# A change to a kernel

A Trainium2 kernel in Tile. Each change is traced through the code before it is run; then its result is given, and at the end why.

## The inputs

From the reference program:

~~~python
D_MODEL = 1024
BATCH = 1
SEQ = 1024
DEPTH = 1
MLSTM_HEADS = 4
MLSTM_HEAD_DIM = D_MODEL // MLSTM_HEADS
MLSTM_WIDTH = MLSTM_HEADS * MLSTM_HEAD_DIM
MLSTM_CONV = 4
MLSTM_CHUNK = 128
ATTN_GROUPS = ((128, 1), (512, 4), (2048, 16))
ATTN_HEADS_PER_GROUP = 8
ATTN_HEAD_DIM = 64
ATTN_N_GROUPS = len(ATTN_GROUPS)
ATTN_HEADS = ATTN_N_GROUPS * ATTN_HEADS_PER_GROUP
ATTN_WIDTH = ATTN_HEADS * ATTN_HEAD_DIM
ATTN_OUT = ATTN_HEADS_PER_GROUP * ATTN_HEAD_DIM
ATTN_BLOCK = 128
N_BUCKETS = 32
MAX_DISTANCE = 2048
D_FF = -(-8 * D_MODEL // (3 * 256)) * 256
EPS = 1e-6
IN_SIZES = (MLSTM_WIDTH, MLSTM_WIDTH, MLSTM_WIDTH, 2 * MLSTM_HEADS, MLSTM_WIDTH,
            ATTN_WIDTH, ATTN_WIDTH, ATTN_WIDTH, 2 * D_MODEL)
IN_WIDTH = sum(IN_SIZES)
kernel_name = "hybrid_mlstm_dilated_swa_gated"
_drawn_inputs = setup_inputs
def setup_inputs(seed: int = 0) -> dict:
    key = jax.random.key(seed)
    ks = jax.random.split(key, 20)
    nrm = lambda k, shape, scale: jax.random.normal(k, shape, jnp.float32) * scale
    x = jax.random.normal(ks[0], (BATCH, SEQ, D_MODEL), jnp.float32)
    norm_mix_g = 1.0 + nrm(ks[1], (DEPTH, D_MODEL), 0.02)
    w_in = nrm(ks[2], (DEPTH, D_MODEL, IN_WIDTH), D_MODEL ** -0.5)
    ig_bias = nrm(ks[3], (DEPTH, MLSTM_HEADS), 0.1)
    fg_bias = jnp.linspace(3.0, 6.0, MLSTM_HEADS, dtype=jnp.float32)[None] + nrm(ks[4], (DEPTH, MLSTM_HEADS), 0.1)
    b_gate_if = jnp.concatenate([ig_bias, fg_bias], axis=-1)
    conv_w = nrm(ks[5], (DEPTH, MLSTM_CONV, 2 * MLSTM_WIDTH), MLSTM_CONV ** -0.5)
    conv_b = nrm(ks[6], (DEPTH, 2 * MLSTM_WIDTH), 0.02)
    mlstm_norm_g = 1.0 + nrm(ks[7], (DEPTH, MLSTM_WIDTH), 0.02)
    w_proj_a = nrm(ks[8], (DEPTH, MLSTM_WIDTH, D_MODEL), MLSTM_WIDTH ** -0.5)
    w_proj_b = nrm(ks[9], (DEPTH, ATTN_OUT, D_MODEL), ATTN_OUT ** -0.5)
    w_out = nrm(ks[10], (DEPTH, D_MODEL, D_MODEL), D_MODEL ** -0.5)
    norm_ffn_g = 1.0 + nrm(ks[11], (DEPTH, D_MODEL), 0.02)
    w_gate = nrm(ks[12], (DEPTH, D_MODEL, D_FF), D_MODEL ** -0.5)
    w_up = nrm(ks[13], (DEPTH, D_MODEL, D_FF), D_MODEL ** -0.5)
    w_down = nrm(ks[14], (DEPTH, D_FF, D_MODEL), D_FF ** -0.5)
    rel_bias = nrm(ks[15], (N_BUCKETS, ATTN_HEADS), 0.5)
    norm_final_g = 1.0 + nrm(ks[16], (D_MODEL,), 0.02)
    return {"x": x, "norm_mix_g": norm_mix_g, "w_in": w_in, "b_gate_if": b_gate_if,
            "conv_w": conv_w, "conv_b": conv_b, "mlstm_norm_g": mlstm_norm_g,
            "w_proj_a": w_proj_a, "w_proj_b": w_proj_b, "w_out": w_out,
            "norm_ffn_g": norm_ffn_g, "w_gate": w_gate, "w_up": w_up, "w_down": w_down,
            "rel_bias": rel_bias, "norm_final_g": norm_final_g}
def setup_inputs(seed=0):
    import zlib
    import numpy as np
    out = dict(_drawn_inputs(seed))
    spreads = {}
    factors = {'norm_mix_g': 4.859,
     'conv_b': 64.0,
     'mlstm_norm_g': 22.676,
     'norm_ffn_g': 10.653,
     'norm_final_g': 23.332}
    for name, (base, spread) in spreads.items():
        noise = np.random.default_rng([zlib.crc32(name.encode()), seed]).standard_normal(out[name].shape)
        drawn = base * np.exp(spread * noise) if base else spread * noise
        out[name] = __import__('jax').numpy.asarray(drawn.astype(out[name].dtype))
    for name, factor in factors.items():
        out[name] = (out[name] * factor).astype(out[name].dtype)
    return out
~~~

## The kernel

This version passes the check below. Parts that the changes do not touch are left out, as marked.

~~~python
import math
from contextlib import ExitStack
import numpy as np
import concourse.bass as bass
import concourse.tile as tile
from concourse import mybir
from concourse._compat import with_exitstack
F32 = mybir.dt.float32
F32R = mybir.dt.float32r
I32 = mybir.dt.int32
AF = mybir.ActivationFunctionType
ALU = mybir.AluOpType
AX = mybir.AxisListType
PSUM = bass.MemoryType.PSUM
DRAM = bass.MemoryType.DRAM
P = 128
S = 1024
D = 1024
NT = S // P
KD = D // P
D_FF = 2816
EPS = 1e-6
NEG = -1e30
C_QM, C_KM, C_VM, C_IF, C_O = 0, 1024, 2048, 3072, 3080
C_QA, C_KA, C_VA, C_GA, C_GB = 4104, 5640, 7176, 8712, 9736
NH = 4
DH = 256
DIL = (1, 4, 8)
def f(ap):
    return ap.bitcast(F32)
@with_exitstack
def layer_kernel(ctx, tc, x, norm_mix_g, w_in, b_gate_if, conv_w, conv_b, mlstm_norm_g,
                 w_proj_a, w_proj_b, w_out, norm_ffn_g, w_gate, w_up, w_down, rel_bias,
                 norm_final_g, cst, oh, out):
    nc = tc.nc
    ACT, DVE, POOL, PE, SP = nc.scalar, nc.vector, nc.gpsimd, nc.tensor, nc.sync
    cp = ctx.enter_context(tc.tile_pool(name="cp", bufs=1))
    sb = ctx.enter_context(tc.tile_pool(name="sb", bufs=1))
    ps = ctx.enter_context(tc.tile_pool(name="ps", bufs=1, space=PSUM))
    dr = ctx.enter_context(tc.tile_pool(name="dr", bufs=1, space=DRAM))
    SBT = dict(raw=2, whi=3, wlo=3, h=16, t=12, sm=2, u=4, e=2, c=6, s=3, pt=2, bias=1, num=1, st=2)
    PST = dict(mm=3, S=2, PT=2, PV=1)
    cnt = [0]
    def T(tag, shape, dt=F32):
        cnt[0] += 1
        return sb.tile(list(shape), dt, tag=tag, bufs=SBT[tag], name=f"{tag}{cnt[0]}")
    def PS(tag, shape=(P, 512)):
        cnt[0] += 1
        return ps.tile(list(shape), F32, tag=tag, bufs=PST[tag], name=f"p{tag}{cnt[0]}")
    def C(name, shape, dt=F32):
        return cp.tile(list(shape), dt, tag=name, name=name)
    def small(n):
        cnt[0] += 1
        return cp.tile([P, n], F32, tag="small", bufs=24, name=f"small{cnt[0]}")
    cs = C("cs", (P, 2, P))
    ident, dneg = cs[:, 0, :], cs[:, 1, :]
    ACT.dma_start(cs, cst[:, 0:2 * P].rearrange("p (a b) -> p a b", b=P))
    x_t = [T("t", (P, D)) for t in range(NT)]
    def load_x(t):
        SP.dma_start(x_t[t], x[t * P:(t + 1) * P, :])
    def param_cols(name, srcs):
        n = sum(k for k, _ in srcs)
        rows, cols = T("s", (n, P)), C(name, (P, n))
        r0 = 0
        for k, src in srcs:
            SP.dma_start(rows[r0:r0 + k, :], src)
            r0 += k
        pp = PS("PV")
        PE.transpose(pp[:, :n], rows, ident[:n, :n])
        DVE.tensor_copy(cols, pp[:, :n])
        return cols
    load_x(0)
    g_mix = param_cols("g_mix", [(8, norm_mix_g.rearrange("(k p) -> k p", p=P))])
    load_x(1)
    def raw_piece(src, r0, nk, c0, ncol, tag="raw"):
        raw = T(tag, (P, nk, ncol))
        with tc.high_priority():
            SP.dma_start(raw, src[r0:r0 + nk * P, c0:c0 + ncol].rearrange("(k p) c -> p k c", p=P))
        return raw
    def split(dh, dl, src):
        with tc.high_priority():
            ACT.activation(dh, src, AF.Copy)
            POOL.tensor_tensor(dl, src, f(dh), op=ALU.subtract)
# ... lines 84 to 86 left out
    def rsqrt(dst, src, tag):
        n = dst.shape[-1]
        seed = C(f"rq_s{tag}", (P, n), I32)
        DVE.tensor_scalar(seed, src.bitcast(I32), -0.5, float(0x5F3759DF), op0=ALU.mult, op1=ALU.add)
        y = seed.bitcast(F32)
        t1 = C(f"rq_t{tag}", (P, n))
        for i in range(3):
            DVE.tensor_tensor(t1, y, y, op=ALU.mult)
            DVE.scalar_tensor_tensor(t1, t1, -0.5, src, op0=ALU.mult, op1=ALU.mult)
            DVE.scalar_tensor_tensor(dst, t1, 1.5, y, op0=ALU.add, op1=ALU.mult)
            y = dst
# ... lines 98 to 100 left out
    def inv_rms(dst, ssq, tag):
        n = dst.shape[-1]
        v, t1 = small(n), small(n)
        ACT.activation(t1, ssq, AF.Sqrt, bias=eps_c, scale=1.0 / D)
        DVE.tensor_scalar(v, ssq, 1.0 / D, EPS, op0=ALU.mult, op1=ALU.add)
        DVE.reciprocal(dst, t1)
        DVE.tensor_tensor(t1, dst, dst, op=ALU.mult)
        DVE.scalar_tensor_tensor(t1, t1, -0.5, v, op0=ALU.mult, op1=ALU.mult)
        DVE.scalar_tensor_tensor(dst, t1, 1.5, dst, op0=ALU.add, op1=ALU.mult)
    def sum_sq(ssq, xt):
        ACT.activation(T("sm", (P, D)), xt, AF.Square, accum_out=ssq)
    def norm_hT(src, dst, gcol, hT, groups, tag):
        t0 = 0
        for gi, n in enumerate(groups):
# ... lines 115 to 118 left out
            for j in range(n):
                DVE.tensor_scalar(dst[t0 + j], src[t0 + j], r[:, j:j + 1], None, op0=ALU.mult)
            per = 4 // n
            for k0 in range(0, KD, per):
                pt = PS(("S", "PV", "PT", "S", "PT")[(k0 // per) % 5], (P, per, n * P))
                for k in range(per):
                    for j in range(n):
                        PE.transpose(pt[:, k, j * P:(j + 1) * P], dst[t0 + j][:, (k0 + k) * P:(k0 + k + 1) * P], ident)
                for k in range(per):
                    kk = k0 + k
                    hi, lo = (h_[:, t0 * P:(t0 + n) * P] for h_ in hT[kk])
                    ACT.activation(hi, pt[:, k, :], AF.Copy, scale=gcol[:, kk:kk + 1])
                    DVE.scalar_tensor_tensor(lo, pt[:, k, :], gcol[:, kk:kk + 1], f(hi), op0=ALU.mult, op1=ALU.subtract)
            t0 += n
    hT = [(T("h", (P, S), F32R), T("h", (P, S), F32R)) for _ in range(KD)]
    norm_hT(x_t, x_t, g_mix, hT, (2, 2, 4), "m")
    x_t = None
    def w_tiles(src, r0, K, c0):
        res = [(T("whi", (P, K, P), F32R), T("wlo", (P, K, P), F32R)) for _ in range(2)]
        for p in range(0, K, 4):
            raw = raw_piece(src, r0 + p * P, 4, c0, 256)
            for m in range(2):
                split(res[m][0][:, p:p + 4, :], res[m][1][:, p:p + 4, :], raw[:, :, m * P:(m + 1) * P])
        return res
    def gemm_w(src, r0, K, c0, mov, evac):
        wt = w_tiles(src, r0, K, c0)
        for m, n in ((m, n) for m in range(2) for n in range(2)):
            wh, wl = wt[m]
            p = PS("mm")
            sl = slice(n * 512, (n + 1) * 512)
            for k in range(K):
                mh, ml = mov[k]
                PE.matmul(p, wh[:, k, :], mh[:, sl], start=(k == 0), stop=False)
                PE.matmul(p, wh[:, k, :], ml[:, sl], start=False, stop=False)
                PE.matmul(p, wl[:, k, :], mh[:, sl], start=False, stop=(k == K - 1))
            evac(m, n, p)
    def gemm_h(src, r0, c0, ncol, K, stat, evac, raws=None, ts=range(NT), tags=(("whi", "wlo"),) * 2, quick=False):
        pieces = []
        for kp in range(0, K, 4):
# ... lines 158 to 176 left out
        def __init__(self, lo_eng):
            self.lo_eng, self.t = lo_eng, {}
        def alloc(self, tag, *names):
            for nme in names:
                for k2 in range(2):
                    self.t[nme, k2] = (T(tag, (P, 2, 512), F32R), T(tag, (P, 2, 512), F32R))
        def put(self, name, k, src):
            hi, lo = (t_[:, k % 2, :] for t_ in self.t[name, k // 2])
            ACT.activation(hi, src, AF.Copy)
            self.lo_eng(name).tensor_tensor(lo, src, f(hi), op=ALU.subtract)
        def get(self, name):
            return [tuple(t_[:, k % 2, :] for t_ in self.t[name, k // 2]) for k in range(4)]
    PRODS = (("P1", "A11", "B11"), ("P7", "S3", "T3"), ("P6", "S2", "T2"), ("P5", "S1", "T1"),
             ("P2", "A12", "B21"), ("P4", "A22", "T4"), ("P3", "S4", "B22"))
    def w7(src, c0, done):
        r0, r1 = raw_piece(src, 0, 4, c0, 256), raw_piece(src, 4 * P, 4, c0, 256)
        a11, a21, a12, a22 = r0[:, :, :P], r0[:, :, P:], r1[:, :, :P], r1[:, :, P:]
        sa, sb_ = T("sm", (P, 2, 4, P)), T("sm", (P, 2, 4, P))
        s1, s2, s3, s4 = sa[:, 0], sa[:, 1], sb_[:, 0], sb_[:, 1]
        DVE.tensor_tensor(s1, a21, a22, op=ALU.add)
        DVE.tensor_tensor(s2, s1, a11, op=ALU.subtract)
        DVE.tensor_tensor(s3, a11, a21, op=ALU.subtract)
        DVE.tensor_tensor(s4, a12, s2, op=ALU.subtract)
        return w_forms(dict(A11=a11, S2=s2, S3=s3, S1=s1, A12=a12, A22=a22, S4=s4),
                       [pr[1] for pr in PRODS if pr[1] not in done])
    def w_forms(full, names):
        ops = {}
        for i in range(0, len(names), 2):
            two = names[i:i + 2]
            wh, wl = (T(tg, (P, len(two), 4, P), F32R) for tg in ("whi", "wlo"))
            for j, nme in enumerate(two):
                split(wh[:, j], wl[:, j], full[nme])
                ops[nme] = (wh[:, j], wl[:, j])
        return ops
    def run_s(ops, name, B, bank, start):
        fa, fb = next(pr[1:] for pr in PRODS if pr[0] == name)
        wh, wl = ops[fa]
        for k in range(4):
            bh, bl = B[fb][k]
            PE.matmul(bank, wh[:, k, :], bh, start=start and k == 0, stop=False, skip_group_check=True)
            PE.matmul(bank, wh[:, k, :], bl, start=False, stop=False, skip_group_check=True)
            PE.matmul(bank, wl[:, k, :], bh, start=False, stop=k == 3, skip_group_check=True)
    def gemm_s_front(src, c0, B, evac, utag):
        raw = T("raw", (P, KD, P))
        SP.dma_start(raw, src[:, c0:c0 + P].rearrange("(k p) c -> p k c", p=P))
        ops = w_forms(dict(A11=raw[:, 0:4, :], A12=raw[:, 4:8, :]), ["A11", "A12"])
        ba, u1 = PS("mm"), T(utag, (P, 512))
        run_s(ops, "P1", B, ba, True)
        ACT.activation(u1, ba, AF.Copy)
        run_s(ops, "P2", B, ba, False)
        evac(0, 0, ba, None)
        return u1
    def gemm_s(src, c0, B, evac, bk=("mm",) * 4, u1=None):
        front = u1 is not None
        ops = w7(src, c0, ("A11", "A12") if front else ())
        ba, bc, u2, u3 = PS(bk[0]), PS(bk[1]), T("u", (P, 512)), T("u", (P, 512))
        if not front:
            run_s(ops, "P1", B, ba, True)
            u1 = T("u", (P, 512))
            with tc.high_priority():
                ACT.activation(u1, ba, AF.Copy)
        run_s(ops, "P7", B, bc, True)
        run_s(ops, "P6", B, ba, front)
        with tc.high_priority():
            if front:
                DVE.tensor_tensor(u2, u1, ba, op=ALU.add)
            else:
                ACT.activation(u2, ba, AF.Copy)
            DVE.tensor_tensor(u3, u2, bc, op=ALU.add)
        bd = PS(bk[2])
        run_s(ops, "P5", B, bd, True)
        evac(1, 1, bd, u3)
        if not front:
            bx = PS(bk[3])
            run_s(ops, "P2", B, bx, True)
            evac(0, 0, bx, u1)
        run_s(ops, "P4", B, bc, False)
        evac(1, 0, bc, u2)
        run_s(ops, "P3", B, bd, False)
        evac(0, 1, bd, u2)
    def natural(t):
        return slice(t * P, (t + 1) * P)
    RC = P // 8 + 7
    R_d = dr.tile([3, 8, RC, 384], F32, name="R_d", tag="R_d")
    def bias_rows():
        rb = C("rb", (33, 24))
        DVE.memset(rb, 1.0)
        SP.dma_start(rb[0:32, :], rel_bias)
        for g in range(3):
            oh_s = T("s", (33, 384))
            SP.dma_start(oh_s, oh[:, g * 384:(g + 1) * 384])
            pr = PS("PV")
            PE.matmul(pr[:8, :384], rb[:, g * 8:(g + 1) * 8], oh_s, start=True, stop=True)
            rs_ = T("s", (8, 384))
            ACT.activation(rs_, pr[:8, :384], AF.Copy)
            SP.dma_start(R_d[g], rs_[:, None, :].to_broadcast([8, RC, 384]))
    def perm_views(g, ap_nat, n):
        d = DIL[g]
        return ap_nat if d == 1 else ap_nat.rearrange("p (n r) -> p r n", r=d)
    def perm_dst(g, tile_, n):
        d = DIL[g]
        if d == 1:
            return tile_[:, n * 512:(n + 1) * 512]
        w = 512 // d
        return tile_.rearrange("p (r n) -> p r n", r=d)[:, :, n * w:(n + 1) * w]
    def nat_view(g, tile_, half):
        d = DIL[g]
        if d == 1:
            return tile_[:, half * 512:(half + 1) * 512]
        return tile_.rearrange("p (n r) -> p r n", r=d)[:, half * d // 2:(half + 1) * d // 2, :]
    def perm_cols(g, ap512):
        d = DIL[g]
        return ap512 if d == 1 else ap512.rearrange("p (r n) -> p r n", r=d // 2)
    def key_tokens(g):
        d = DIL[g]
        if d == 1:
            return natural
        per = S // d // P
        def tok(t):
            r, nb = divmod(t, per)
            return slice(r + d * nb * P, r + d * nb * P + d * (P - 1) + 1, d)
        return tok
    def key_blocks(g, qt):
        if g == 0:
            return [qt - 1, qt] if qt else [qt]
        if g == 1:
            return [qt - 1, qt] if qt % 2 else [qt]
        return [qt]
    nums_d = [[dr.tile([P, S], F32, name=f"num_d{g}{i}", tag=f"num_d{g}{i}") for i in range(4)] for g in range(3)]
    ml_d = dr.tile([2, 3, 8, S], F32, name="ml_d", tag="ml_d")
    c_d = dr.tile([3, 8, S], F32, name="c_d", tag="c_d")
    def h_stat(toks):
        return lambda k, t: (hT[k][0][:, toks(t)], hT[k][1][:, toks(t)])
    va_d = {(Pi, g): dr.tile([S, 256], F32, name=f"va_d{Pi}{g}", tag=f"va_d{Pi}{g}") for Pi in range(2) for g in range(3)}
    vm_d = [dr.tile([P, NT, DH], F32, name=f"vm_d{h}", tag=f"vm_d{h}") for h in range(NH)]
    ifp, bif = C("ifp", (P, NT, 8)), C("bif", (P, 8))
    def mlstm_v(h):
        vd = vm_d[h]
        nco = 264 if h == NH - 1 else 256
        st = [None]
        def ev_v(t, p):
            if t % 2 == 0:
                st[0] = T("u", (P, 2, DH))
            DVE.tensor_copy(st[0][:, t % 2, :], p[:, 0:DH])
            if h == NH - 1:
                DVE.tensor_tensor(ifp[:, t, :], p[:, DH:DH + 8], bif, op=ALU.add)
            if t % 2:
                SP.dma_start(vd[:, t - 1:t + 1, :], st[0])
        gemm_h(w_in, 0, C_VM + h * DH, nco, KD, h_stat(natural), ev_v, raw0 if h == NH - 1 else None,
               tags=(("whi", "wlo"), ("whi", "wlo") if h == NH - 1 else ("num", "sm")))
    def w7v(src, c0):
        def pieces(r0, cc, tag):
            if tag == "raw":
                raw = raw_piece(src, r0, 4, cc, 256)
                return [raw[:, 0:2, :], raw[:, 2:4, :]]
            return [raw_piece(src, r0 + 2 * P * i, 2, cc, 256, tag) for i in range(2)]
# ... lines 333 to 336 left out
        def form(src_):
            wh, wl = T("whi", (P, 4, 256), F32R), T("wlo", (P, 4, 256), F32R)
            for i in range(2):
                split(wh[:, 2 * i:2 * i + 2, :], wl[:, 2 * i:2 * i + 2, :], src_[i])
            return wh, wl
# ... lines 342 to 352 left out
    def gemm_sv(ops, stat, evac):
        prods = dict((n_, (a_, b_)) for n_, a_, b_ in PRODS)
        def banks(tag):
            return [PS(tg, (P, 2, 256)) for tg in ("mm", tag)]
        def run(name, bk, start):
            wh, wl = ops[prods[name][0]]
            for j in range(4):
                o = bk[j // 2][:, j % 2, :]
                for k in range(4):
                    sh, sl = stat(prods[name][1], k, j)
                    PE.matmul(o, sh, wh[:, k, :], start=start and j % 2 == 0 and k == 0, stop=False, skip_group_check=True)
                    PE.matmul(o, sh, wl[:, k, :], start=False, stop=False, skip_group_check=True)
                    PE.matmul(o, sl, wh[:, k, :], start=False, stop=k == 3, skip_group_check=True)
        def us():
            return [T(tg, (P, 2, 256)) for tg in ("s", "pt")]
        ba = banks("S")
        run("P1", ba, True)
        u1 = [T("e", (P, 2, 256)) for _ in range(2)]
        for i in range(2):
            ACT.activation(u1[i], ba[i], AF.Copy)
        bc = banks("S")
        run("P7", bc, True)
        run("P6", ba, False)
        u2 = us()
        u3 = [T("s", (P, 2, 256)), T("bias", (P, 2, 256))]
        for i in range(2):
            ACT.activation(u2[i], ba[i], AF.Copy)
            DVE.tensor_tensor(u3[i], u2[i], bc[i], op=ALU.add)
        bd = banks("PT")
        run("P5", bd, True)
        for i in range(2):
            evac(1, 1, i, bd[i], u3[i])
        bx = banks("PT")
        run("P2", bx, True)
        for i in range(2):
            evac(0, 0, i, bx[i], u1[i])
# ... lines 389 to 394 left out
    def v_stat(name, k, j):
        return tuple(t_[:, j * P:(j + 1) * P] for t_ in Bq[name][k])
    def attn_v(g):
        def ev(m, n, jp, p, add):
            t_ = T("u", (P, 2, 256))
            DVE.tensor_tensor(t_, p, add, op=ALU.add)
            r0 = (4 * n + 2 * jp) * P
            SP.dma_start(va_d[m, g][r0:r0 + 2 * P, :].rearrange("(j p) c -> p j c", p=P), t_)
        gemm_sv(w7v(w_in, C_VA + g * 512), v_stat, ev)
    def mlstm_v2(h):
        def ev(m, n, jp, p, add):
            t_ = T("u", (P, 2, DH))
            DVE.tensor_tensor(t_, p, add, op=ALU.add)
            SP.dma_start(vm_d[h + m][:, 4 * n + 2 * jp:4 * n + 2 * jp + 2, :], t_)
        gemm_sv(w7v(w_in, C_VM + h * DH), v_stat, ev)
    def attn_unit(c0, g, name):
        qd = dr.tile([2, P, S], F32, name=name, tag=name)
        def ev(m, n, p, add):
            t_ = T("e", (P, 512))
            d = DIL[g]
            with tc.high_priority():
                if d == 1:
                    DVE.tensor_tensor(t_, p, add, op=ALU.add)
                    SP.dma_start(qd[m, :, n * 512:(n + 1) * 512], t_)
                else:
                    tv = t_.rearrange("p (r n) -> p r n", r=d)
                    DVE.tensor_tensor(tv, perm_views(g, p, n), perm_views(g, add, n), op=ALU.add)
                    SP.dma_start(perm_dst(g, qd[m], n), tv)
        gemm_s(w_in, c0, Bq, ev)
        return qd
    def mlstm_unit(c0, name):
        qd = dr.tile([2, P, S], F32, name=name, tag=name)
        def ev(m, n, p, add):
            t_ = T("e", (P, 512))
            with tc.high_priority():
                DVE.tensor_tensor(t_, p, add, op=ALU.add)
                SP.dma_start(qd[m, :, n * 512:(n + 1) * 512], t_)
        gemm_s(w_in, c0, Bq, ev)
        return qd
    def attn_core(Pi, g, hp, qd, kd, nm, ll):
        h0 = 4 * Pi + 2 * hp
        bt = T("bias", (P, 2, 256))
        for a in range(2):
            SP.dma_start(bt[:, a, :], bass.AP(tensor=R_d.tensor, offset=R_d.offset + (g * 8 + h0 + a) * RC * 384 + 127,
                                              ap=[[384 - 8, P // 8], [384 - 1, 8], [1, 256]]))
        nq = 4 if g == 2 else 2
        pv = None
        num = T("num", (P, S))
        for q0 in range(0, NT, nq):
            if q0 % 4 == 0:
                kt0 = key_blocks(g, q0)[0]
                nk = q0 + 4 - kt0
                qT, kT, vt = T("c", (P, 512)), T("c", (P, nk * P)), T("c", (P, nk, P))
                SP.dma_start(qT, qd[hp, :, q0 * P:q0 * P + 512])
                SP.dma_start(kT, kd[hp, :, kt0 * P:(kt0 + nk) * P])
                d, vd = DIL[g], va_d[Pi, g][:, hp * P:(hp + 1) * P]
                if g == 0:
                    SP.dma_start(vt, vd[kt0 * P:(kt0 + nk) * P, :].rearrange("(b p) c -> p b c", p=P))
                elif g == 1:
                    for r in range(2):
                        SP.dma_start(vt[:, 2 * r:2 * r + 2, :], vd.rearrange("(b p d) c -> d p b c", d=d, p=P)[kt0 // 2 + r])
                else:
                    SP.dma_start(vt, vd.rearrange("(p d) c -> p d c", d=d)[:, kt0:kt0 + nk, :])
            blocks = [[(qt, b) for b in key_blocks(g, qt)] for qt in range(q0, q0 + nq)]
            width = sum(len(b) for b in blocks) * P
            sps = [PS("S") for _ in range(2)]
            o = 0
            for bl in blocks:
                qt, b0 = bl[0]
                w = len(bl) * P
                for a in range(2):
                    PE.matmul(sps[a][:, o:o + w], qT[a * 64:(a + 1) * 64, qt % 4 * P:(qt % 4 + 1) * P],
                              kT[a * 64:(a + 1) * 64, (b0 - kt0) * P:(b0 - kt0) * P + w], start=True, stop=True)
                o += w
            if q0 % 4 == 0:
                pv = PS("PV")
            pTs = []
            for a in range(2):
                c = h0 + a
                sp = sps[a]
                s = T("s", (P, 512))
                lens = [len(b) for b in blocks]
                if len(set(lens)) == 1:
                    w = lens[0] * P
                    sv = s[:, :width].rearrange("p (q w) -> p q w", w=w)
                    DVE.scalar_tensor_tensor(sv, sp[:, :width].rearrange("p (q w) -> p q w", w=w), 0.125,
                                             bt[:, a, None, 256 - w:].to_broadcast([P, nq, w]), op0=ALU.mult, op1=ALU.add)
                    DVE.tensor_reduce(nm[:, q0:q0 + nq, c:c + 1], sv, axis=AX.X, op=ALU.max, negate=True)
                else:
                    o = 0
                    for bl in blocks:
                        w = len(bl) * P
                        DVE.scalar_tensor_tensor(s[:, o:o + w], sp[:, o:o + w], 0.125, bt[:, a, 256 - w:], op0=ALU.mult, op1=ALU.add)
                        DVE.tensor_reduce(nm[:, bl[0][0], c:c + 1], s[:, o:o + w], axis=AX.X, op=ALU.max, negate=True)
                        o += w
                o = 0
                for bl in blocks:
                    qt, w = bl[0][0], len(bl) * P
                    ACT.activation(s[:, o:o + w], s[:, o:o + w], AF.Exp, bias=nm[:, qt, c:c + 1],
                                   accum_out=ll[:, qt, c:c + 1])
                    o += w
                tp = PS("PT")
                for i in range(width // P):
                    PE.transpose(tp[:, i * P:(i + 1) * P], s[:, i * P:(i + 1) * P], ident)
                pT = T("pt", (P, 512))
                DVE.tensor_copy(pT[:, :width], tp[:, :width])
                pTs.append(pT)
            i = 0
            for bl in blocks:
                o = (bl[0][0] % 4) * P
                for j, (qt, b) in enumerate(bl):
                    for a in range(2):
                        PE.matmul(pv[a * 64:(a + 1) * 64, o:o + P], vt[:, b - kt0, a * 64:(a + 1) * 64],
                                  pTs[a][:, i * P:(i + 1) * P], start=(j == 0), stop=(j == len(bl) - 1))
                    i += 1
            if (q0 + nq) % 4 == 0:
                half = (q0 + nq) // 4 - 1
                DVE.tensor_copy(nat_view(g, num, half), perm_cols(g, pv))
        SP.dma_start(nums_d[g][2 * Pi + hp], num)
    def attn_rows(g, nm, ll):
        d = DIL[g]
        w = 512 // d
        for i, src in enumerate((nm, ll)):
            rows = [T("s", (8, 512)) for _ in range(2)]
            for half in range(2):
                pr = PS("S")
                for j in range(4):
                    PE.transpose(pr[:8, j * P:(j + 1) * P], src[:, half * 4 + j, :], ident)
                if d == 1:
                    DVE.tensor_copy(rows[half], pr[:8, :])
                else:
                    pv_ = pr.rearrange("p (r n) -> p r n", r=d // 2)
                    for n in range(2):
                        dv = rows[n].rearrange("p (n r) -> p r n", r=d)
                        DVE.tensor_copy(dv[:, half * d // 2:(half + 1) * d // 2, :], pv_[:8, :, n * w:(n + 1) * w])
            for n in range(2):
                SP.dma_start(ml_d[i, g, :, n * 512:(n + 1) * 512], rows[n])
    def attn_combine():
        R1, R2 = C("cmb0", (P, 3, 64)), C("cmb1", (P, 3, 64))
        mn, den = T("pt", (P, 64)), T("pt", (P, 64))
        for i, R in enumerate((R1, R2)):
            SP.dma_start(R, bass.AP(tensor=ml_d.tensor, offset=ml_d.offset + i * 24 * S, ap=[[64, P], [8 * S, 3], [1, 64]]))
        DVE.tensor_tensor(mn, R1[:, 0, :], R1[:, 1, :], op=ALU.min)
        DVE.tensor_tensor(mn, mn, R1[:, 2, :], op=ALU.min)
        DVE.tensor_tensor(R1, mn[:, None, :].to_broadcast([P, 3, 64]), R1, op=ALU.subtract)
        ACT.activation(R1, R1, AF.Exp)
        DVE.tensor_tensor(R2, R1, R2, op=ALU.mult)
        DVE.tensor_tensor(den, R2[:, 0, :], R2[:, 1, :], op=ALU.add)
        DVE.tensor_tensor(den, den, R2[:, 2, :], op=ALU.add)
        DVE.reciprocal(den, den)
        DVE.tensor_tensor(R1, R1, den[:, None, :].to_broadcast([P, 3, 64]), op=ALU.mult)
        SP.dma_start(bass.AP(tensor=c_d.tensor, offset=c_d.offset, ap=[[64, P], [8 * S, 3], [1, 64]]), R1)
    yb_d = [dr.tile([P, S], F32, name=f"yb_d{i}", tag=f"yb_d{i}") for i in range(4)]
    def attn_sum(i):
        for n in range(2):
            sl = slice(n * 512, (n + 1) * 512)
            acc = None
            for g in range(3):
                cb, nu = T("c", (P, 512)), T("c", (P, 512))
                base = c_d[g, 2 * i]
                for a in range(2):
                    SP.dma_start(cb[a * 64:(a + 1) * 64, :],
                                 bass.AP(tensor=base.tensor, offset=base.offset + a * S + n * 512, ap=[[0, 64], [1, 512]]))
                SP.dma_start(nu, nums_d[g][i][:, sl])
                DVE.tensor_tensor(nu, cb, nu, op=ALU.mult)
                if g:
# ... lines 561 to 564 left out
    gt_d = dr.tile([24, P, S], F32, name="gt_d", tag="gt_d")
    G_A, G_B, G_O = 0, 8, 16
    gate_units = [(G_B + 2 * u, C_GB + u * 256) for u in range(4)] + [(G_O + 2 * u, C_O + u * 256) for u in range(4)] + \
        [(G_A + 2 * u, C_GA + u * 256) for u in range(4)]
    def gate_evac(i0):
        def ev(m, n, p, add):
            t_ = T("e", (P, 512))
            with tc.high_priority():
                DVE.tensor_tensor(t_, p, add, op=ALU.add)
                ACT.activation(t_, t_, AF.Tanh, scale=0.5)
                SP.dma_start(gt_d[i0 + m, :, n * 512:(n + 1) * 512], t_)
        return ev
    def load_gate(tag, i, n):
        t_ = T(tag, (P, 512))
        SP.dma_start(t_, gt_d[i, :, n * 512:(n + 1) * 512])
        return t_
# ... lines 581 to 584 left out
    g_ml, g_ffn, cb_ = C("g_ml", (P, KD)), pm_[:, 8:16], pm_[:, 16:32]
    DVE.tensor_scalar(g_ml, pm_[:, 0:8], 0.5, None, op0=ALU.mult)
    cw = pm_[:, 32:96].rearrange("p (j k) -> p k j", j=4)
    SP.dma_start(bif, bass.AP(tensor=b_gate_if.tensor, offset=b_gate_if.offset, ap=[[0, P], [1, 8]]))
    nm_d = dr.tile([NH, S], F32, name="nm_d", tag="nm_d")
    gates = {}
    def mlstm_gates():
        n = NT * NH
        ig, fg = ifp[:, :, 0:4], ifp[:, :, 4:8]
        def G(name):
            return C("g_" + name, (P, NT, NH))
        ezwq = T("s", (P, 4, NT, NH))
        e, z, w, q = (ezwq[:, i] for i in range(4))
        DVE.scalar_tensor_tensor(e, fg, -1.0, fg, op0=ALU.mult, op1=ALU.max)
        ACT.activation(e, e, AF.Exp, scale=-1.0)
        DVE.tensor_scalar(z, e, 2.0, None, op0=ALU.add)
        DVE.reciprocal(z, z)
        DVE.tensor_tensor(z, z, e, op=ALU.mult)
        DVE.tensor_tensor(w, z, z, op=ALU.mult)
        DVE.tensor_scalar(q, w, 1.0 / 19, None, op0=ALU.mult)
        for j in range(17, 1, -2):
            DVE.scalar_tensor_tensor(q, q, 1.0 / j, w, op0=ALU.add, op1=ALU.mult)
        DVE.scalar_tensor_tensor(q, q, 1.0, z, op0=ALU.add, op1=ALU.mult)
        DVE.tensor_scalar(q, q, -2.0, None, op0=ALU.mult)
        lf = G("lf")
        DVE.scalar_tensor_tensor(lf, fg, 0.0, q, op0=ALU.min, op1=ALU.add)
        c2 = T("s", (P, 2, P))
        SP.dma_start(c2, cst[:, 2 * P:].rearrange("p (a b) -> p a b", b=P))
        tri, ones = c2[:, 0, :], c2[:, 1, :]
        pb = PS("PV")
        lff = lf.rearrange("p i h -> p (i h)")
        PE.matmul(pb[:, 0:n], tri, lff, start=True, stop=True)
        PE.matmul(pb[:, n:2 * n], ones, lff, start=True, stop=True)
        b, tot, c = G("b"), G("tot"), G("c")
        DVE.tensor_copy(b.rearrange("p i h -> p (i h)"), pb[:, 0:n])
        DVE.tensor_copy(tot.rearrange("p i h -> p (i h)"), pb[:, n:2 * n])
        DVE.tensor_tensor(c, ig, b, op=ALU.subtract)
# ... lines 622 to 625 left out
        DVE.tensor_tensor_scan(cm, cT, cT, NEG, op0=ALU.max, op1=ALU.max)
# ... lines 627 to 640 left out
        SP.dma_start(bass.AP(tensor=nm_d.tensor, offset=nm_d.offset, ap=[[P, NT], [S, NH], [1, P]]), nT)
# ... lines 642 to 645 left out
        ACT.activation(em, em, AF.Exp, scale=-1.0)
        c1 = C("g_c1", (P, NT, NH))
        wi, wk, dec = C("g_wi", (P, NT, NH)), C("g_wk", (P, NT, NH)), C("g_dec", (P, NT // 2, NH))
        DVE.tensor_tensor(c1, c, tot, op=ALU.add)
# ... lines 650 to 660 left out
    ya_d = [dr.tile([P, S], F32, name=f"ya_d{k}", tag=f"ya_d{k}") for k in range(KD)]
    def conv_silu(qd, base, a):
        xr, y = T("c", (P, 2, 259)), T("c", (P, 2, 256))
        rd = qd.rearrange("m p s -> p m s")
# ... lines 665 to 676 left out
        DVE.scalar_tensor_tensor(y, th, 1.0, y, op0=ALU.add, op1=ALU.mult)
        return y
    def mlstm_core(h, qd, kd):
        em, c0, c1, wi, wk, dec = (gates[n_] for n_ in ("em", "c", "c1", "wi", "wk", "dec"))
        st8 = None
        for hf in range(2):
# ... lines 683 to 688 left out
            for aa in range(2):
# ... lines 690 to 695 left out
                def nbc(i):
                    return nb[:, (i % 4) * P:(i % 4 + 1) * P]
# ... lines 698 to 717 left out
                E = T("pt", (P, 384))
# ... lines 719 to 798 left out
        DVE.tensor_tensor(lo, t1s[k], f(hi), op=ALU.subtract)
    ORDER = "m0 a00 a01 r0 m1 a10 a11 r1 m2 a20 a21 r2 c m3 g0 s0 g1 s1 g2 s2 g3 s3 g8 g9 g10 g11".split()
# ... lines 801 to 805 left out
    def gate_unit(i):
        i0, c0 = gate_units[i]
        gemm_s(w_in, c0, Bq, gate_evac(i0))
    nm, ll = ([C(f"{n_}{g}", (P, NT, 8)) for g in range(3)] for n_ in ("nm", "ll"))
    def attn_pair(g, Pi):
        qd = attn_unit(C_QA + g * 512 + Pi * 256, g, f"qa_d{g}{Pi}")
        kd = attn_unit(C_KA + g * 512 + Pi * 256, g, f"ka_d{g}{Pi}")
        for hp in range(2):
            attn_core(Pi, g, hp, qd, kd, nm[g], ll[g])
    def mlstm_head(h):
        qd = mlstm_unit(C_QM + h * DH, f"qm_d{h}")
        kd = mlstm_unit(C_KM + h * DH, f"km_d{h}")
        gate_unit(4 + h)
        mlstm_core(h, qd, kd)
# ... lines 820 to 832 left out
    mB_d = dr.tile([KD, P, S], F32, name="mB_d", tag="mB_d")
    def load_split(src, tag):
        res = [(T(tag, (P, S), F32R), T(tag, (P, S), F32R)) for _ in src]
        for s_, (hi, lo) in zip(src, res):
            for n in range(2):
                t_, sl = T("c", (P, 512)), slice(n * 512, (n + 1) * 512)
                SP.dma_start(t_, s_[:, sl])
                split(hi[:, sl], lo[:, sl], t_)
        return res
    def merge_b():
        ybs = load_split(yb_d, "t")
        qa = forms_a()
        for u in range(4):
            def ev_z(m, n, p):
                t_ = load_gate("s" if m == 0 else "pt", G_B + 2 * u + m, n)
                DVE.scalar_tensor_tensor(t_, t_, 1.0, p, op0=ALU.add, op1=ALU.mult)
                SP.dma_start(mB_d[2 * u + m, :, n * 512:(n + 1) * 512], t_)
            gemm_w(w_proj_b, 0, 4, u * 256, ybs, ev_z)
        return qa
# ... lines 852 to 855 left out
        def put(kt, n, t_):
            if n == 0 or kt < 6:
                pr = T("h" if n == 0 else "t" if kt < 4 else "sm", (P, 2, 512), F32R)
                hi, lo = pr[:, 0], pr[:, 1]
            else:
                hi, lo = T("c", (P, 512), F32R), T("c", (P, 512), F32R)
            mg[kt][n] = (hi, lo)
            ACT.activation(hi, t_, AF.Copy)
            (DVE if kt > 5 or n == 0 else POOL).tensor_tensor(lo, t_, f(hi), op=ALU.subtract)
        def fetch(n):
            for kt in range(6):
                t_ = T(("st", "bias", "st", "num")[kt % 4], (P, 512))
                SP.dma_start(t_, mg_d[kt, :, n * 512:(n + 1) * 512])
                put(kt, n, t_)
# ... lines 870 to 893 left out
        def load(tg, k, n):
            t_ = T(tg, (P, 512))
            SP.dma_start(t_, ya_d[k][:, n * 512:(n + 1) * 512])
            return t_
# ... lines 898 to 908 left out
        def late():
            qa.alloc("t", "T4", "B22")
            t2 = qa.get("T2")
            for k in range(4):
                y21, y22, x2 = load("c", 4 + k, 0), load("c", 4 + k, 1), T("c", (P, 512))
                DVE.tensor_tensor(x2, f(t2[k][0]), f(t2[k][1]), op=ALU.add)
                DVE.tensor_tensor(y21, y21, x2, op=ALU.subtract)
                qa.put("T4", k, y21)
                qa.put("B22", k, y22)
        return qa, late
    mg_d = dr.tile([6, P, S], F32, name="mg_d", tag="mg_d")
    wo = []
    AB = ("mm", "mm", "S", "PT")
    qa, late = merge_b()
    mg = merge_a(qa, late)
    x1_d = dr.tile([S, D], F32, name="x1_d", tag="x1_d")
    act_d = dr.tile([512, S], F32, name="act_d", tag="act_d")
    f_d = [dr.tile([P, 512], F32, name=f"f_d{k}", tag=f"f_d{k}") for k in range(KD)]
# ... lines 927 to 932 left out
    def mg_stat(k, t):
        return tuple(t_[:, t % 4 * P:(t % 4 + 1) * P] for t_ in mg[k][t // 4])
# ... lines 935 to 937 left out
            def ev(t, p):
                sl = slice(u * 256, (u + 1) * 256)
                DVE.scalar_tensor_tensor(acc[t][:, sl], p, 0.5, acc[t][:, sl], op0=ALU.mult, op1=ALU.add)
# ... lines 941 to 985 left out
    NB = D_FF // 256
    NS = 9
    FORMS = ("B11", "T2", "B21", "T3", "T1", "T4", "B22")
    fm_d = [{nme: dr.tile([P, 512], F32, name=f"fm_d{b}{nme}", tag=f"fm_d{b}{nme}") for nme in FORMS} for b in range(NS)]
# ... lines 990 to 993 left out
        def ev_g(m, n, p, add):
            t_ = sil[m, n] = T("c", (P, 512))
            if add is not None:
                DVE.tensor_tensor(t_, p, add, op=ALU.add)
                p = t_
            ACT.activation(t_, p, AF.Silu)
        def ev_u(m, n, p, add):
            t_ = sil[m, n]
            if add is None:
                DVE.tensor_tensor(t_, t_, p, op=ALU.mult)
            else:
                xu = T("s", (P, 512))
                DVE.tensor_tensor(xu, p, add, op=ALU.add)
                DVE.tensor_tensor(t_, t_, xu, op=ALU.mult)
            if b >= NS:
                SP.dma_start(act_d[(2 * (b - NS) + m) * P:(2 * (b - NS) + m + 1) * P, n * 512:(n + 1) * 512], t_)
# ... lines 1010 to 1026 left out
    X = [[T("c", (P, 2, 256)) for _ in range(2)] for _ in range(2)]
    BK, nf = 3, [-1]
    DTAG = dict(B11="t", T2="h", B21="t", T3="t", T1="h", T4="h", B22="h")
    for B in range(NS // BK):
# ... lines 1031 to 1045 left out
        for cg in range(2):
            def wpiece(half, m, tags):
                c0 = cg * 512 + m * 256
                rows = w_down[B * BK * 256:(B + 1) * BK * 256, c0:c0 + 256].rearrange("(k i p) c -> i p k c", i=2, p=P)[half]
                res, k0 = [], 0
                for tg, nk in tags:
                    t_ = T(tg, (P, nk, 256))
                    SP.dma_start(t_, rows[:, k0:k0 + nk, :])
                    res.append((t_, slice(k0, k0 + nk)))
                    k0 += nk
                return res
# ... lines 1057 to 1060 left out
            def form(src_):
                wh, wl = T("whi", (P, BK, 256), F32R), T("wlo", (P, BK, 256), F32R)
                for t_, ks in src_:
                    split(wh[:, ks, :], wl[:, ks, :], t_)
                return wh, wl
# ... lines 1066 to 1069 left out
            DVE.tensor_tensor(a21_, a11_, a21_, op=ALU.subtract)
            allk = slice(0, BK)
            for nme, src_ in (("S2", [(s2, allk)]), ("A12", a12), ("S3", a21), ("S1", [(s1, allk)]), ("A22", a22)):
                ops[nme] = form(src_)
# ... lines 1074 to 1078 left out
            def banks():
                nb[0] += 1
                return [PS(tg, (P, 2, 256)) for tg in ("mm", ("S", "PT")[nb[0] % 2])]
            def run(nme, af, bk, start):
                wh, wl = ops[af]
                for j in range(4):
                    o = bk[j // 2][:, j % 2, :]
                    for k in range(BK):
                        sh, sl = (fo[nme][k][:, i, j * P:(j + 1) * P] for i in range(2))
                        PE.matmul(o, sh, wh[:, k, :], start=start and j % 2 == 0 and k == 0, stop=False, skip_group_check=True)
                        PE.matmul(o, sh, wl[:, k, :], start=False, stop=False, skip_group_check=True)
                        PE.matmul(o, sl, wh[:, k, :], start=False, stop=k == BK - 1, skip_group_check=True)
            def to_acc(m, n, bk):
                sl = slice(cg * 512 + m * 256, cg * 512 + (m + 1) * 256)
                for j in range(4):
                    a_ = acc[4 * n + j][:, sl]
                    DVE.tensor_tensor(a_, a_, bk[j // 2][:, j % 2, :], op=ALU.add)
            def to_x(bk, first=False):
                for i in range(2):
                    if first:
                        ACT.activation(X[cg][i], bk[i], AF.Copy)
                    else:
                        DVE.tensor_tensor(X[cg][i], X[cg][i], bk[i], op=ALU.add)
            ba = banks()
            run("B11", "A11", ba, True)
            to_x(ba, B == 0)
            bb = banks()
            run("T2", "S2", bb, True)
            to_x(bb)
            run("B21", "A12", ba, False)
            to_acc(0, 0, ba)
            bc = banks()
            run("T3", "S3", bc, True)
            to_acc(1, 1, bc)
            bd = banks()
            run("T1", "S1", bd, True)
            to_acc(1, 1, bd)
            run("T4", "A22", bc, False)
# ... lines 1117 to 1122 left out
    gf = T("h", (P, D))
    SP.dma_start(gf, bass.AP(tensor=norm_final_g.tensor, offset=norm_final_g.offset, ap=[[0, P], [1, D]]))
    K4 = 2 * (NB - NS)
    ac, wd = [], []
    for c in range(2):
        wd.append([])
        for k0 in range(0, K4, 2):
            raw = T("raw", (P, 2, 512))
# ... lines 1131 to 1135 left out
    for k in range(K4):
        pair = T("t", (P, S), F32R), T("t", (P, S), F32R)
        for n in range(2):
            sl = slice(n * 512, (n + 1) * 512)
            nf[0] += 1
            ar = T(("pt", "pt", "bias", "e", "e", "st", "st")[nf[0] % 7], (P, 512))
            SP.dma_start(ar, act_d[k * P:(k + 1) * P, sl])
            split(pair[0][:, sl], pair[1][:, sl], ar)
        ac.append(pair)
    for t in range(NT):
        ssq, sd = small(2), small(1)
        for c in range(2):
            p = PS("mm")
            for k in range(K4):
                (ah, al), (wh, wl) = (t_[:, natural(t)] for t_ in ac[k]), wd[c][k]
                PE.matmul(p, ah, wh, start=(k == 0), stop=False)
                PE.matmul(p, ah, wl, start=False, stop=False)
                PE.matmul(p, al, wh, start=False, stop=(k == K4 - 1))
            sl = slice(c * 512, (c + 1) * 512)
            DVE.tensor_tensor(acc[t][:, sl], acc[t][:, sl], p, op=ALU.add)
            ACT.activation(T("s", (P, 512)), acc[t][:, sl], AF.Square, accum_out=ssq[:, c:c + 1])
        DVE.tensor_tensor(ssq[:, 0:1], ssq[:, 0:1], ssq[:, 1:2], op=ALU.add)
        inv_rms(sd, ssq[:, 0:1], f"o{t}")
        for c in range(2):
            sl = slice(c * 512, (c + 1) * 512)
            DVE.scalar_tensor_tensor(acc[t][:, sl], acc[t][:, sl], sd, gf[:, sl], op0=ALU.mult, op1=ALU.mult)
            (SP if c else ACT).dma_start(out[t * P:(t + 1) * P, sl], acc[t][:, sl])
_INS = ["x", "norm_mix_g", "w_in", "b_gate_if", "conv_w", "conv_b", "mlstm_norm_g", "w_proj_a",
        "w_proj_b", "w_out", "norm_ffn_g", "w_gate", "w_up", "w_down", "rel_bias", "norm_final_g"]
def _constants():
    idx = np.arange(P)
    ident = np.eye(P, dtype=np.float32)
    tri = (idx[:, None] <= idx[None, :]).astype(np.float32)
    dneg = np.where(idx[:, None] > idx[None, :], NEG, 0.0).astype(np.float32)
    ones = np.ones((P, P), np.float32)
    cst = np.concatenate([ident, dneg, tri, ones], axis=1)
    oh = np.zeros((33, 3, 384), np.float32)
    for g, dil in enumerate(DIL):
        for j in range(384):
            d = 255 - j
            if d < 0 or d > P or (g == 2 and d % 2):
                oh[32, g, j] = NEG
                continue
            n = d * dil
            b = n if n < 16 else min(31, 16 + int(np.float32(math.log(n / 16) / math.log(2048 / 16) * 16)))
            oh[b, g, j] = 1.0
    return cst, oh.reshape(33, 3 * 384)
def kernel(**inputs):
    import concourse.bacc as _bacc
    import concourse.tile as _tile
    from concourse.bass_utils import run_bass_kernel_spmd as _run
    nc = _bacc.Bacc("TRN2", target_bir_lowering=False, num_devices=1)
    arrays, args = {}, []
    for name in _INS:
        a = np.asarray(inputs[name])
        if name not in ("rel_bias", "norm_final_g"):
            a = a[0]
        arrays[f"in_{name}"] = np.ascontiguousarray(a)
    arrays["in_cst"], arrays["in_oh"] = _constants()
    for name, a in arrays.items():
        args.append(nc.dram_tensor(name, a.shape, mybir.dt.from_np(a.dtype), kind="ExternalInput").ap())
    out = nc.dram_tensor("out", (1, S, D), F32, kind="ExternalOutput").ap()
    with _tile.TileContext(nc, schedule_with_timeline_sim=True) as tc:
        layer_kernel(tc, *args, out[0])
    r = _run(nc, [arrays], core_ids=[0])
    return r.results[0]["out"]
~~~

## The check

Each version is built for the chip and then run in the instruction-level simulator with its race detector on. The run must end, and the outputs must be finite and agree with the reference within bounds. A version can fail by a data race, a semaphore race, a deadlock, NaN or inf, wrong values, a read of memory that it has not written, or a refusal by the build. The simulator fills memory that was never written with NaN and refuses most reads of bytes that still belong to an earlier tile. Tile gives a tile its slot at its first write; tiles of one tag take their slots in the order in which the code first writes them, while other ready work may be reordered; a deadlock over slots is found when the kernel is built.

## Change 1, to the kernel above

~~~diff
--- before.py
+++ after.py
@@ -25,7 +25,7 @@
 C_QA, C_KA, C_VA, C_GA, C_GB = 4104, 5640, 7176, 8712, 9736
 NH = 4
 DH = 256
-DIL = (1, 4, 8)
+DIL = (1, 4, 16)
 def f(ap):
     return ap.bitcast(F32)
 @with_exitstack
@@ -432,12 +432,14 @@
         gemm_s(w_in, c0, Bq, ev)
         return qd
     def attn_core(Pi, g, hp, qd, kd, nm, ll):
+        if g == 2:
+            return attn_core64(Pi, hp, qd, kd, nm, ll)
         h0 = 4 * Pi + 2 * hp
         bt = T("bias", (P, 2, 256))
         for a in range(2):
             SP.dma_start(bt[:, a, :], bass.AP(tensor=R_d.tensor, offset=R_d.offset + (g * 8 + h0 + a) * RC * 384 + 127,
                                               ap=[[384 - 8, P // 8], [384 - 1, 8], [1, 256]]))
-        nq = 4 if g == 2 else 2
+        nq = 2
         pv = None
         num = T("num", (P, S))
         for q0 in range(0, NT, nq):
@@ -450,11 +452,9 @@
                 d, vd = DIL[g], va_d[Pi, g][:, hp * P:(hp + 1) * P]
                 if g == 0:
                     SP.dma_start(vt, vd[kt0 * P:(kt0 + nk) * P, :].rearrange("(b p) c -> p b c", p=P))
-                elif g == 1:
+                else:
                     for r in range(2):
                         SP.dma_start(vt[:, 2 * r:2 * r + 2, :], vd.rearrange("(b p d) c -> d p b c", d=d, p=P)[kt0 // 2 + r])
-                else:
-                    SP.dma_start(vt, vd.rearrange("(p d) c -> p d c", d=d)[:, kt0:kt0 + nk, :])
             blocks = [[(qt, b) for b in key_blocks(g, qt)] for qt in range(q0, q0 + nq)]
             width = sum(len(b) for b in blocks) * P
             sps = [PS("S") for _ in range(2)]
@@ -510,6 +510,58 @@
             if (q0 + nq) % 4 == 0:
                 half = (q0 + nq) // 4 - 1
                 DVE.tensor_copy(nat_view(g, num, half), perm_cols(g, pv))
+        SP.dma_start(nums_d[g][2 * Pi + hp], num)
+    def attn_core64(Pi, hp, qd, kd, nm, ll):
+        g, h0 = 2, 4 * Pi + 2 * hp
+        d, vd = DIL[g], va_d[Pi, g][:, hp * P:(hp + 1) * P]
+        bt = T("bias", (P, 2, 256))
+        for a in range(2):
+            for e in range(2):
+                SP.dma_start(bt[e * 64:(e + 1) * 64, a, 0:64],
+                             bass.AP(tensor=R_d.tensor, offset=R_d.offset + (g * 8 + h0 + a) * RC * 384 + 255,
+                                     ap=[[384 - 8, 8], [384 - 1, 8], [1, 64]]))
+        num = T("num", (P, S))
+        for H in range(2):
+            qT, kT, vt = T("c", (P, 512)), T("c", (P, 512)), T("c", (P, 4, P))
+            for t_, src in ((qT, qd), (kT, kd)):
+                SP.dma_start(t_, src[hp, :, H * 512:(H + 1) * 512])
+            for u in range(2):
+                SP.dma_start(vt[u * 64:(u + 1) * 64], vd.rearrange("(n r) c -> n r c", r=d)[:, 8 * H + 4 * u:8 * H + 4 * u + 4, :])
+            sps = [PS("S") for _ in range(2)]
+            for q, u, e in ((q, u, e) for q in range(2) for u in range(2) for e in range(2)):
+                r = slice((4 * u + 2 * q + e) * 64, (4 * u + 2 * q + e + 1) * 64)
+                for a in range(2):
+                    PE.matmul(sps[a][e * 64:(e + 1) * 64, (2 * q + u) * 64:(2 * q + u + 1) * 64],
+                              qT[a * 64:(a + 1) * 64, r], kT[a * 64:(a + 1) * 64, r], start=True, stop=True)
+            pTs = []
+            for a in range(2):
+                c = h0 + a
+                s = T("s", (P, 512))
+                sv = s[:, :256].rearrange("p (b w) -> p b w", w=64)
+                DVE.scalar_tensor_tensor(sv, sps[a][:, :256].rearrange("p (b w) -> p b w", w=64), 0.125,
+                                         bt[:, a, None, 0:64].to_broadcast([P, 4, 64]), op0=ALU.mult, op1=ALU.add)
+                DVE.tensor_reduce(nm[:, 4 * H:4 * H + 4, c].rearrange("p (u q) -> p q u", u=2),
+                                  sv.rearrange("p (q u) w -> p q u w", q=2), axis=AX.X, op=ALU.max, negate=True)
+                for q in range(2):
+                    for u in range(2):
+                        t, o = 4 * H + 2 * u + q, (2 * q + u) * 64
+                        ACT.activation(s[:, o:o + 64], s[:, o:o + 64], AF.Exp, bias=nm[:, t, c:c + 1],
+                                       accum_out=ll[:, t, c:c + 1])
+                tp = PS("PT")
+                for q in range(2):
+                    PE.transpose(tp[:, q * P:(q + 1) * P], s[:, q * P:(q + 1) * P], ident)
+                pT = T("pt", (P, 512))
+                DVE.tensor_copy(pT[:, :256], tp[:, :256])
+                pTs.append(pT)
+            pv = [PS("PV"), PS("PT")]
+            for q, e, u in ((q, e, u) for q in range(2) for e in range(2) for u in range(2)):
+                r = 2 * q + e
+                for a in range(2):
+                    PE.matmul(pv[u][a * 64:(a + 1) * 64, r * 64:(r + 1) * 64], vt[u * 64:(u + 1) * 64, r, a * 64:(a + 1) * 64],
+                              pTs[a][u * 64:(u + 1) * 64, q * P + e * 64:q * P + (e + 1) * 64], start=True, stop=True)
+            nv = num.rearrange("p (n r) -> p r n", r=d)
+            for u in range(2):
+                DVE.tensor_copy(nv[:, 8 * H + 4 * u:8 * H + 4 * u + 4, :], pv[u][:, 0:256].rearrange("p (r n) -> p r n", r=4))
         SP.dma_start(nums_d[g][2 * Pi + hp], num)
     def attn_rows(g, nm, ll):
         d = DIL[g]
@@ -1173,7 +1225,7 @@
     for g, dil in enumerate(DIL):
         for j in range(384):
             d = 255 - j
-            if d < 0 or d > P or (g == 2 and d % 2):
+            if d < 0 or d > P:
                 oh[32, g, j] = NEG
                 continue
             n = d * dil
~~~

### Trace

1. The hunks in order.
- `DIL[2]` goes from 8 to 16: touches `perm_views`, `perm_dst`, `nat_view`, `perm_cols`, `key_tokens`, `attn_unit`, `attn_rows`, `_constants`.
- `attn_core` sends g == 2 to `attn_core64`; `nq` becomes 2.
- The g == 2 `vt` load is removed; the g == 1 load moves under `else`.
- New `attn_core64`: SBUF tags bias, num, c, s, pt; PSUM tags S, PT, PV; reads `R_d`, `qd`, `kd`, `va_d`; writes `nm`, `ll`, `nums_d`.
- `_constants` drops the odd-distance mask for g == 2.
Partly left out: the driver over `ORDER`, `attn_sum`, `gemm_sv`, `w7v`.

2. Layout of `qd` and `kd` with d = 16. `tv[p, r, n']` takes column n'*16 + r of the 512-token half n, with n' < 32. `perm_dst` has w = 32 and views the row as (r n), n = 64, sliced n*32:(n+1)*32. Token 512n + 16n' + r lands in column r*64 + 32n + n'. Token 0 goes to column 0, token 533 (n=1, n'=1, r=5) to 320+33 = 353, token 1023 to 1023. Each residue is one block of 64 columns. `key_tokens(2)` would have per = 1024//16//128 = 0, but no printed line calls it. Groups 0 and 1 had nq = 2 before and keep their loads.

3. Bias. Column j of g == 2 in `oh` encodes distance 255 - j, bucket of distance*16. The new AP starts at 255; partition 8i + k adds 376i + 383k, which modulo the row length 384 is -(8i + k). Partition p, column c reads j = 255 - p + c, distance p - c, masked with NEG for c > p. j runs from 192 to 318. The largest offset is 255 + 7*376 + 7*383 + 63 = 5631, below RC*384 = 23*384 = 8832. Both halves e get the same 64x64 table. Only `bt[:, a, 0:64]` is written and `bt[:, a, None, 0:64]` is all that is read. The reference dilation is 16 with window 2048, 128 steps; distances reach 63, so only the causal mask acts. The old scheme used even distances times 8, the same token distances.

4. Loads. `qT` for H holds residues 8H to 8H+7, local index rl. `vd` viewed "(n r) c -> n r c" gives [64, 16, 128]; partitions u*64 + n, slot r hold token 16n + 8H + 4u + r. H=0, u=0: residues 0-3; H=1, u=1: residues 12-15. All 128 partitions and 4 slots are written.

5. Score matmuls. rl = 4u + 2q + e. The output is `sps[a]`, partitions e*64.., columns (2q+u)*64... Trips: (0,0,0) rl 0, columns 0:64; (0,1,1) rl 5, partitions 64:128, columns 64:128; (1,1,1) rl 7, columns 192:256. K = 64 from partition a*64 for both operands, M = 64, N = 64. Can two row tiles share a bank? The Trainium skill, "PSUM — Partial Sum Buffer", states that TensorE writes from different row tiles of one tiling mode into one bank and quadrant collide when nothing orders them, while column tiles may share a bank on disjoint partitions. The row tile is a, and `sps[0]`, `sps[1]` are two live tiles in separate banks; e is the column tile. Every matmul has `start=True, stop=True`: it clears bits only and overwrites its own block, nothing accumulates. Columns 0:256 are written on 128 partitions, the range read by `sps[a][:, :256]`.

6. Statistics. Block 2q + u of `sv` is indexed [q, u]. The destination `nm[:, 4H:4H+4, c]` viewed "p (u q) -> p q u" puts [q, u] at t = 4H + 2u + q, the same t as the Exp's `bias=nm[:, t, c:c + 1]`. H=0: (q,u) = (0,0)→0, (0,1)→2, (1,0)→1, (1,1)→3. All eight t are written for each head. The input is [P,2,2,64], reduced on X into [P,2,2], strides 8 and 16 elements inside the partition, fp32 in SBUF. The diagonal is unmasked, so every maximum is finite and `ll` is at least 1.

7. Does `attn_rows` decode this? Tile t, partition e*64 + n holds residue 8H + 4u + 2q + e. With j = t - 4H = 2u + q, the transposed column is j*128 + e*64 + n = (4u + 2q + e)*64 + n = rl*64 + n. `pv_` uses r = d//2 = 8, n = 64; w = 32. `dv` is [8, 16, 32], sliced half*8:(half+1)*8, from `pv_[:8, :, n*32:(n+1)*32]`: token 512n + 16n' + 8*half + rl. This matches step 2.

8. Transposes. `s[:, q*128:(q+1)*128]` has columns u*64 + key; `tp` gets partition u*64 + key, column q*128 + e*64 + query. `s[:, :256]`, `tp[:, :256]` and `pT[:, :256]` are written and read over the same range.

9. PV matmuls. `vt[u*64.., r = 2q+e, a*64..]` is residue 8H + 4u + 2q + e; the moving operand `pTs[a][u*64.., q*128 + e*64..]` is the same residue. Both start at partition u*64. The row tile is u, written to `pv[u]`, tags PV and PT, separate banks. The column tile is a, on partitions a*64 of one bank. Columns r*64 for r = 0..3 cover 0:256. The copy writes `nv[:, 8H+4u+r, n]` = `num[:, 16n + residue]`; over H and u all 16 residues, so all 1024 columns are written before the DMA to `nums_d`.

10. Slots. PT has 2: per H the order is tp(a=0), tp(a=1), pv[1]. pv[1] needs tp(a=0) released, which happens after the DVE copy to `pTs[0]`; that depends only on the transposes, earlier in code. At H=1, tp(a=0) takes the slot freed by tp(a=1), tp(a=1) the slot freed by pv[1]'s copy, which depends on H=0 work alone. PV (1): freed by the copy at the end of each H. S (2): both freed by the scalar_tensor_tensor. pt (2): both held until the PV matmuls, then freed. c (6): three per H, as in the old path. s (3): two per H. bias and num (1): one per call, as before. No cycle forms; a PT tile held from outside would come from the left-out driver, and the printed callers hold none.

11. Space and engines. Every new tile is no larger than an existing one of its tag: `vt` 2 KiB, `bt` 2 KiB, PSUM tiles one bank. PSUM is read only by DVE, one PSUM input per instruction. The two-input DVE instruction has operands starting at partition 0. The DMAs are fp32 to fp32 from SP with a contiguous last dim; the `qd` store has 128-byte runs, 128*16 descriptors over 16 engines. Tile orders `nm` reduce before Exp and the two `vt` half loads before their matmuls by tile dependencies.

12. Weighing. Index maps agree across `attn_unit`, `attn_core64`, `attn_rows` and the bias table; no unwritten range is read and no slot cycle forms. The riskiest new access is the pair of concurrent row-tile matmuls into PSUM, closed by `pv = [PS("PV"), PS("PT")]` and `sps[a]`, one bank per row tile. A residual risk is the strided destination of the reduce and any left-out use of `key_tokens(2)`. The forecast is a pass.

Verdict before the run: it passes the check (chance of passing: 82 in 100).

### Result

The version passed the check.

## Why change 1 passed

A near version failed with a data race:

~~~text
PsumBankConflict: PSUM bank conflict (core 0): PE WRITE(pPV1360_8176) and the earlier PE WRITE(pPV1360_8176) both use PSUM bank 0, partitions 0-31, and nothing orders them: the earlier instruction is PE instruction #4341 and engine PE is only synchronized with PE instructions through #4332. PSUM collision: two Tensor Engine matmuls from different row tiles (stationary operands at SBUF partitions 0 and 64, tiling mode 64x64) write the same PSUM bank quadrant (partitions 0-63 and 0-63) without ordering. The PE array runs different row tiles of one tiling mode concurrently; on trn2 this is NRT error 1004 (PSUM_COLLISION) at 4 or more fp32 columns per matmul and silently wrong sums at 1-2 column [cut]
~~~

From that version to this one:

~~~diff
--- before.py
+++ after.py
@@ -534,5 +534,5 @@
                     PE.matmul(sps[a][e * 64:(e + 1) * 64, (2 * q + u) * 64:(2 * q + u + 1) * 64],
                               qT[a * 64:(a + 1) * 64, r], kT[a * 64:(a + 1) * 64, r], start=True, stop=True)
-            pv, pTs = PS("PV"), []
+            pTs = []
             for a in range(2):
                 c = h0 + a
@@ -554,10 +554,13 @@
                 DVE.tensor_copy(pT[:, :256], tp[:, :256])
                 pTs.append(pT)
-            for q, u, e in ((q, u, e) for q in range(2) for u in range(2) for e in range(2)):
-                r = 4 * u + 2 * q + e
+            pv = [PS("PV"), PS("PT")]
+            for q, e, u in ((q, e, u) for q in range(2) for e in range(2) for u in range(2)):
+                r = 2 * q + e
                 for a in range(2):
-                    PE.matmul(pv[a * 64:(a + 1) * 64, r * 64:(r + 1) * 64], vt[u * 64:(u + 1) * 64, 2 * q + e, a * 64:(a + 1) * 64],
+                    PE.matmul(pv[u][a * 64:(a + 1) * 64, r * 64:(r + 1) * 64], vt[u * 64:(u + 1) * 64, r, a * 64:(a + 1) * 64],
                               pTs[a][u * 64:(u + 1) * 64, q * P + e * 64:q * P + (e + 1) * 64], start=True, stop=True)
-            DVE.tensor_copy(nat_view(g, num, H), perm_cols(g, pv))
+            nv = num.rearrange("p (n r) -> p r n", r=d)
+            for u in range(2):
+                DVE.tensor_copy(nv[:, 8 * H + 4 * u:8 * H + 4 * u + 4, :], pv[u][:, 0:256].rearrange("p (r n) -> p r n", r=4))
         SP.dma_start(nums_d[g][2 * Pi + hp], num)
     def attn_rows(g, nm, ll):
~~~

The easiest place to break was the PV loop of `attn_core64`. Both operands start at partition u*64 (`vt[u * 64:(u + 1) * 64, ...]`, `pTs[a][u * 64:(u + 1) * 64, ...]`), so u selects the PE row tile. The rule comes from the Trainium skill, "PSUM — Partial Sum Buffer": TensorE writes from different row tiles of one tiling mode must not hit one bank and quadrant unordered, while column tiles may share a bank. The message states the same rule.

`pv = [PS("PV"), PS("PT")]` keeps it: u=0 and u=1 write two live tiles in separate banks, and `a` only picks output partitions, the column tile.

The near version had one `PS("PV")` tile, written as `pv[a * 64:(a + 1) * 64, r * 64:(r + 1) * 64]` with r = 4u + 2q + e. For a=0, both u wrote partitions 0-63 of that bank, in disjoint columns. The message names pPV1360_8176 twice, with stationary operands at partitions 0 and 64: likely a u=0 and a u=1 matmul of a=0.

In the old `attn_core` a single `pv` was safe because `vt[:, b - kt0, ...]` spans all 128 partitions, one row tile. Behaviour on the chip: not run.

The trace in hindsight. The forecast was right. Step 9 decided it: row tile u goes to `pv[u]`, "separate banks"; step 5 closed the same risk for `sps[a]`. Step 11's count, "128*16 descriptors over 16 engines", holds: 128 partitions × 16 runs of 32 fp32. Steps 2 and 10 rested on left-out lines (a call of `key_tokens(2)`, a PT tile held by the driver); the pass settles both for the simulator, and also the strided destination of the `tensor_reduce`.

To carry over. When a change packs K=64 matmuls whose operands start at partitions 0 and 64, check that the two start partitions do not write one PSUM bank and quadrant unordered in one tiling mode, most simply by giving each its own PSUM tile; disjoint columns of one bank and quadrant do not separate row tiles.
